# Layer 1 convolution input: RMS norm factor moved behind the gated projection, with the job order, gating handshake and tap schedule rearranged

A Trainium2 kernel in raw Bass, reviewed for correctness before it was run.

## The reference

~~~python
import jax, jax.numpy as jnp
from jax import lax
import numpy as np
D_MODEL = 1024
BATCH = 1
SEQ = 512
DEPTH = 2
DEC_BATCH = 8
DEC_SEQ = 1
PAST_LEN = 1024
PAGE_SIZE = 128
SB_HEADS = 8
SB_HEAD_DIM = 64
D_SB = SB_HEADS * SB_HEAD_DIM
Q_BLOCK = 128
SB_BIAS_INIT = -7.0
POOL_WINDOWS = (2, 4, 8, 16)
N_POOL_GROUPS = len(POOL_WINDOWS)
D_POOL = D_MODEL // 2
POOL_GD = D_POOL // N_POOL_GROUPS
POOL_HIST = max(POOL_WINDOWS) - 1
D_CONV = D_MODEL
CONV_WIDTH = 31
CONV_HIST = CONV_WIDTH - 1
N_EXPERT_GROUPS = 4
EXPERTS_PER_GROUP = 4
N_EXPERTS = N_EXPERT_GROUPS * EXPERTS_PER_GROUP
TOP_K_IN_GROUP = 2
D_EXPERT = D_MODEL // 2
D_PLE = 256
N_AB_LAYERS = (DEPTH + 1) // 2
N_C_LAYERS = DEPTH // 2
EPS = 1e-6
kernel_name = 'stickbreak_pool_conformer_hmoe_decoder_step'
def rmsnorm(x, g):
    xf = x.astype(jnp.float32)
    y = xf * lax.rsqrt(jnp.mean(xf * xf, axis=-1, keepdims=True) + EPS)
    return (y * g.astype(jnp.float32)).astype(x.dtype)
def layernorm(x, g, b):
    xf = x.astype(jnp.float32)
    mu = jnp.mean(xf, axis=-1, keepdims=True)
    xc = xf - mu
    y = xc * lax.rsqrt(jnp.mean(xc * xc, axis=-1, keepdims=True) + EPS)
    return (y * g.astype(jnp.float32) + b.astype(jnp.float32)).astype(x.dtype)
def sb_block(q, k, v, bias, q_pos, k_pos):
    z = jnp.einsum('bqhd,bkhd->bhqk', q, k, preferred_element_type=jnp.float32) * (SB_HEAD_DIM ** -0.5)
    z = z + bias.astype(jnp.float32)[None, :, None, None]
    causal = (k_pos[None, :] < q_pos[:, None])[None, None]
    log_stay = jnp.where(causal, jax.nn.log_sigmoid(-z), 0.0)
    between = lax.cumsum(log_stay, axis=3, reverse=True) - log_stay
    weight = jnp.where(causal, jnp.exp(jax.nn.log_sigmoid(z) + between), 0.0)
    return jnp.einsum('bhqk,bkhd->bqhd', weight.astype(v.dtype), v)
def sb_attention(q, k, v, bias, pos0):
    b, tq, h, dh = q.shape
    tk = k.shape[1]
    k_pos = jnp.arange(tk)
    q_pos = pos0 + jnp.arange(tq)
    if tq <= Q_BLOCK:
        return sb_block(q, k, v, bias, q_pos, k_pos)
    nb = tq // Q_BLOCK
    qb = q.reshape(b, nb, Q_BLOCK, h, dh).transpose(1, 0, 2, 3, 4)
    pb = q_pos.reshape(nb, Q_BLOCK)
    ob = lax.map(lambda a: sb_block(a[0], k, v, bias, a[1], k_pos), (qb, pb))
    return ob.transpose(1, 0, 2, 3, 4).reshape(b, tq, h, dh)
def multiscale_pool(u, hist, pos0):
    t = u.shape[1]
    xp = jnp.concatenate([hist.astype(u.dtype), u], axis=1)
    xf = xp.astype(jnp.float32)
    cs = jnp.concatenate([jnp.zeros_like(xf[:, :1]), jnp.cumsum(xf, axis=1)], axis=1)
    pos = pos0 + jnp.arange(t)
    outs = []
    for g, w in enumerate(POOL_WINDOWS):
        c = slice(g * POOL_GD, (g + 1) * POOL_GD)
        s = cs[:, POOL_HIST + 1:POOL_HIST + 1 + t, c] - cs[:, POOL_HIST + 1 - w:POOL_HIST + 1 - w + t, c]
        cnt = jnp.minimum(pos + 1, w).astype(jnp.float32)
        outs.append(s / cnt[None, :, None])
    pooled = jnp.concatenate(outs, axis=-1) - u.astype(jnp.float32)
    return pooled.astype(u.dtype), xp[:, -POOL_HIST:]
def conformer_conv(h, hist, w_in, w_dw, b_dw, ln_g, ln_b, w_out):
    a, g = jnp.split(h @ w_in, 2, axis=-1)
    u = a * jax.nn.sigmoid(g)
    up = jnp.concatenate([hist.astype(u.dtype), u], axis=1)
    y = lax.conv_general_dilated(up, w_dw[:, None, :].astype(up.dtype), window_strides=(1,), padding='VALID',
                                 dimension_numbers=('NWC', 'WIO', 'NWC'), feature_group_count=D_CONV) + b_dw
    y = jax.nn.silu(layernorm(y, ln_g, ln_b))
    return y @ w_out, up[:, -CONV_HIST:]
def hier_moe(x, w_rg, b_rg, w_re, b_re, w_gate, w_up, w_down):
    shp = x.shape
    xf = x.reshape(-1, D_MODEL)
    n = xf.shape[0]
    g_logits = (xf @ w_rg + b_rg).astype(jnp.float32)
    g_prob = jax.nn.softmax(g_logits, axis=-1)
    _, g_idx = lax.top_k(g_logits, 1)
    p_group = jnp.take_along_axis(g_prob, g_idx, axis=-1)
    e_logits = (xf @ w_re + b_re).astype(jnp.float32).reshape(n, N_EXPERT_GROUPS, EXPERTS_PER_GROUP)
    e_in = jnp.take_along_axis(e_logits, g_idx[:, :, None], axis=1)[:, 0]
    e_val, e_idx = lax.top_k(e_in, TOP_K_IN_GROUP)
    w_sel = jax.nn.softmax(e_val, axis=-1) * p_group
    expert_id = g_idx * EXPERTS_PER_GROUP + e_idx
    combine = jnp.sum(jax.nn.one_hot(expert_id, N_EXPERTS, dtype=jnp.float32) * w_sel[..., None], axis=1).astype(x.dtype)
    y = jnp.zeros_like(xf)
    for e in range(N_EXPERTS):
        hid = jax.nn.silu(xf @ w_gate[e]) * (xf @ w_up[e])
        y = y + combine[:, e:e + 1] * (hid @ w_down[e])
    return y.reshape(shp)
def per_layer_embedding(h, p, w_ple, w_pg, b_pg, g_pg):
    gate = jax.nn.sigmoid((rmsnorm(h, g_pg) @ w_pg + b_pg).astype(jnp.float32))
    return h + (gate * (p @ w_ple).astype(jnp.float32)).astype(h.dtype)
def trunk(x, p, pos0, past_k, past_v, pool_hist, conv_hist, prm):
    b, t, _ = x.shape
    h = x
    new_k, new_v, new_pool, new_conv = [], [], [], []
    for i in range(DEPTH):
        hn = rmsnorm(h, prm['norm_mix'][i])
        li = i // 2
        if i % 2 == 0:
            proj = hn @ prm['w_in_ab'][li]
            q = proj[..., :D_SB].reshape(b, t, SB_HEADS, SB_HEAD_DIM)
            k = proj[..., D_SB:2 * D_SB].reshape(b, t, SB_HEADS, SB_HEAD_DIM)
            v = proj[..., 2 * D_SB:3 * D_SB].reshape(b, t, SB_HEADS, SB_HEAD_DIM)
            u = proj[..., 3 * D_SB:]
            k_all = jnp.concatenate([past_k[li].astype(k.dtype), k], axis=1)
            v_all = jnp.concatenate([past_v[li].astype(v.dtype), v], axis=1)
            o_sb = sb_attention(q, k_all, v_all, prm['sb_bias'][li], pos0).reshape(b, t, D_SB)
            pooled, pool_state = multiscale_pool(u, pool_hist[li], pos0)
            o_pool = jnp.einsum('btgc,gcd->btgd', pooled.reshape(b, t, N_POOL_GROUPS, POOL_GD),
                                prm['w_pool'][li]).reshape(b, t, D_POOL) * prm['pool_scale'][li]
            mix = jnp.concatenate([o_sb, o_pool], axis=-1) @ prm['w_out_ab'][li]
            new_k.append(k)
            new_v.append(v)
            new_pool.append(pool_state)
        else:
            mix, conv_state = conformer_conv(hn, conv_hist[li], prm['w_in_c'][li], prm['w_dw'][li], prm['b_dw'][li],
                                             prm['ln_g_c'][li], prm['ln_b_c'][li], prm['w_out_c'][li])
            new_conv.append(conv_state)
        h = h + mix
        h = h + hier_moe(rmsnorm(h, prm['norm_ffn'][i]), prm['w_rg'][i], prm['b_rg'][i], prm['w_re'][i], prm['b_re'][i],
                         prm['w_gate_e'][i], prm['w_up_e'][i], prm['w_down_e'][i])
        h = per_layer_embedding(h, p[i], prm['w_ple'][i], prm['w_ple_gate'][i], prm['b_ple_gate'][i], prm['g_ple_gate'][i])
    y = rmsnorm(h, prm['norm_final'])
    return y, jnp.stack(new_k), jnp.stack(new_v), jnp.stack(new_pool), jnp.stack(new_conv)
def setup_inputs(seed: int = 0) -> dict:
    key = jax.random.key(seed)
    ks = iter(jax.random.split(key, 48))
    def nrm(shape, scale=1.0):
        return jax.random.normal(next(ks), shape, jnp.float32) * scale
    n_pages = PAST_LEN // PAGE_SIZE
    n_used = DEC_BATCH * n_pages
    n_phys = n_used + n_used // 4
    page_table = jax.random.permutation(next(ks), n_phys)[:n_used].reshape(DEC_BATCH, n_pages).astype(jnp.int32)
    return {
        'x_prompt': nrm((BATCH, SEQ, D_MODEL)),
        'x_sample': nrm((DEC_BATCH, DEC_SEQ, D_MODEL)),
        'p_prompt': nrm((DEPTH, BATCH, SEQ, D_PLE)),
        'p_sample': nrm((DEPTH, DEC_BATCH, DEC_SEQ, D_PLE)),
        'cache_k': nrm((N_AB_LAYERS, n_phys, PAGE_SIZE, SB_HEADS, SB_HEAD_DIM)),
        'cache_v': nrm((N_AB_LAYERS, n_phys, PAGE_SIZE, SB_HEADS, SB_HEAD_DIM)),
        'state_pool': nrm((N_AB_LAYERS, DEC_BATCH, POOL_HIST, D_POOL)),
        'state_conv': nrm((N_C_LAYERS, DEC_BATCH, CONV_HIST, D_CONV), 0.5),
        'page_table': page_table,
        'norm_mix': 1.0 + nrm((DEPTH, D_MODEL), 0.02),
        'norm_ffn': 1.0 + nrm((DEPTH, D_MODEL), 0.02),
        'norm_final': 1.0 + nrm((D_MODEL,), 0.02),
        'w_in_ab': nrm((N_AB_LAYERS, D_MODEL, 3 * D_SB + D_POOL), D_MODEL ** -0.5),
        'sb_bias': SB_BIAS_INIT + nrm((N_AB_LAYERS, SB_HEADS), 0.5),
        'w_pool': nrm((N_AB_LAYERS, N_POOL_GROUPS, POOL_GD, POOL_GD), POOL_GD ** -0.5),
        'pool_scale': 1.0 + nrm((N_AB_LAYERS, D_POOL), 0.02),
        'w_out_ab': nrm((N_AB_LAYERS, D_SB + D_POOL, D_MODEL), (D_SB + D_POOL) ** -0.5),
        'w_in_c': nrm((N_C_LAYERS, D_MODEL, 2 * D_CONV), D_MODEL ** -0.5),
        'w_dw': nrm((N_C_LAYERS, CONV_WIDTH, D_CONV), CONV_WIDTH ** -0.5),
        'b_dw': nrm((N_C_LAYERS, D_CONV), 0.02),
        'ln_g_c': 1.0 + nrm((N_C_LAYERS, D_CONV), 0.02),
        'ln_b_c': nrm((N_C_LAYERS, D_CONV), 0.02),
        'w_out_c': nrm((N_C_LAYERS, D_CONV, D_MODEL), D_CONV ** -0.5),
        'w_rg': nrm((DEPTH, D_MODEL, N_EXPERT_GROUPS), D_MODEL ** -0.5),
        'b_rg': nrm((DEPTH, N_EXPERT_GROUPS), 0.01),
        'w_re': nrm((DEPTH, D_MODEL, N_EXPERTS), D_MODEL ** -0.5),
        'b_re': nrm((DEPTH, N_EXPERTS), 0.01),
        'w_gate_e': nrm((DEPTH, N_EXPERTS, D_MODEL, D_EXPERT), D_MODEL ** -0.5),
        'w_up_e': nrm((DEPTH, N_EXPERTS, D_MODEL, D_EXPERT), D_MODEL ** -0.5),
        'w_down_e': nrm((DEPTH, N_EXPERTS, D_EXPERT, D_MODEL), D_EXPERT ** -0.5),
        'w_ple': nrm((DEPTH, D_PLE, D_MODEL), D_PLE ** -0.5),
        'w_ple_gate': nrm((DEPTH, D_MODEL, D_MODEL), D_MODEL ** -0.5),
        'b_ple_gate': nrm((DEPTH, D_MODEL), 0.02),
        'g_ple_gate': 1.0 + nrm((DEPTH, D_MODEL), 0.02),
    }
def reference(x_prompt, x_sample, p_prompt, p_sample, cache_k, cache_v, state_pool, state_conv, page_table,
              norm_mix, norm_ffn, norm_final, w_in_ab, sb_bias, w_pool, pool_scale, w_out_ab,
              w_in_c, w_dw, b_dw, ln_g_c, ln_b_c, w_out_c,
              w_rg, b_rg, w_re, b_re, w_gate_e, w_up_e, w_down_e,
              w_ple, w_ple_gate, b_ple_gate, g_ple_gate):
    prm = dict(norm_mix=norm_mix, norm_ffn=norm_ffn, norm_final=norm_final, w_in_ab=w_in_ab, sb_bias=sb_bias,
               w_pool=w_pool, pool_scale=pool_scale, w_out_ab=w_out_ab, w_in_c=w_in_c, w_dw=w_dw, b_dw=b_dw,
               ln_g_c=ln_g_c, ln_b_c=ln_b_c, w_out_c=w_out_c, w_rg=w_rg, b_rg=b_rg, w_re=w_re, b_re=b_re,
               w_gate_e=w_gate_e, w_up_e=w_up_e, w_down_e=w_down_e, w_ple=w_ple, w_ple_gate=w_ple_gate,
               b_ple_gate=b_ple_gate, g_ple_gate=g_ple_gate)
    bp = x_prompt.shape[0]
    n_ab = w_in_ab.shape[0]
    n_c = w_in_c.shape[0]
    empty_kv = jnp.zeros((n_ab, bp, 0, SB_HEADS, SB_HEAD_DIM), x_prompt.dtype)
    zero_pool = jnp.zeros((n_ab, bp, POOL_HIST, D_POOL), x_prompt.dtype)
    zero_conv = jnp.zeros((n_c, bp, CONV_HIST, D_CONV), x_prompt.dtype)
    y_prompt, k_prompt, v_prompt, pool_prompt, conv_prompt = trunk(
        x_prompt, p_prompt, 0, empty_kv, empty_kv, zero_pool, zero_conv, prm)
    db, n_pages = page_table.shape
    past_len = n_pages * PAGE_SIZE
    past_k = cache_k[:, page_table].reshape(n_ab, db, past_len, SB_HEADS, SB_HEAD_DIM)
    past_v = cache_v[:, page_table].reshape(n_ab, db, past_len, SB_HEADS, SB_HEAD_DIM)
    y_sample, k_sample, v_sample, pool_sample, conv_sample = trunk(
        x_sample, p_sample, past_len, past_k, past_v, state_pool, state_conv, prm)
    return (y_prompt, y_sample, k_prompt, v_prompt, pool_prompt, conv_prompt, k_sample, v_sample, pool_sample, conv_sample)
_drawn_inputs = setup_inputs
def setup_inputs(seed=0):
    import zlib
    import numpy as np
    out = dict(_drawn_inputs(seed))
    spreads = {}
    factors = {'norm_final': 8.038,
     'sb_bias': 27.992,
     'ln_g_c': 3.764,
     'ln_b_c': 3.519,
     'b_rg': 4.049,
     'b_re': 5.4,
     'b_ple_gate': 23.265,
     'g_ple_gate': 22.88,
     'cache_k': 8.0,
     'cache_v': 8.0}
    for name, (base, spread) in spreads.items():
        noise = np.random.default_rng([zlib.crc32(name.encode()), seed]).standard_normal(out[name].shape)
        drawn = base * np.exp(spread * noise) if base else spread * noise
        out[name] = __import__('jax').numpy.asarray(drawn.astype(out[name].dtype))
    for name, factor in factors.items():
        out[name] = (out[name] * factor).astype(out[name].dtype)
    return out
~~~

## The kernel before

This version passed the check below.

Parts that the change does not touch are left out, as marked.

~~~python
from contextlib import ExitStack
import concourse.bass as bass
from concourse import mybir
ALU = mybir.AluOpType
ACT = mybir.ActivationFunctionType
F32 = mybir.dt.float32
R32 = mybir.dt.float32r
I32 = mybir.dt.int32
AX = mybir.AxisListType.X
P = 128
D = 1024
KT = D // P
TP, TS = 512, 8
T = TP + TS
HALF = T // 2
RT, NRT = 104, 5
SBH, DH = 8, 64
PAGES, PAGE = 8, 128
KEYS = 8
PIECES = 4
SUB = PAGE // KEYS
N_PHYS = 80
DPOOL, PW = 512, (2, 4, 8, 16)
HIST = 15
CW, CHIST = 31, 30
NG, NPG = 4, 4
NE = NG * NPG
F = 512
FT = F // P
DPLE = 256
EPS = 1e-6
CAP = 128
BLK = 5
EXTRA = (2 * T - 1) // CAP
UNUSED = float(1 << 20)
RING = 6
HU = 2048
NHU = 6 * NE
PAD = 16
CPAD = 30
EARLY = 15
PAIRS = 16
CONV_DVE = 5
GATHERS = 3
MULT = 1.0 / D
G_MIX, G_FFN, G_FIN, B_DW, LN_G, LN_B, B_PG, G_PG, P_SC = 0, 16, 32, 40, 48, 56, 64, 80, 96
N_PRM = 100
def unit_plan():
    units = [("w_in_ab", c) for c in (0, 1, 3, 2)]
    units += [("k", b) for b in range(TS)] + [("v", b) for b in range(TS)]
    units += [("w_out_ab", c) for c in range(2)]
    first_expert = []
    for layer in range(2):
        if layer:
            units += [("w_in_c", c) for c in (0, 2, 1, 3)] + [("w_out_c", c) for c in range(2)]
        first_expert.append(len(units))
        units += [("gate", layer, 0), ("up", layer, 0)]
        for e in range(1, NE):
            units += [("gate", layer, e), ("up", layer, e), ("down", layer, e - 1)]
# ... lines 60 to 63 left out
UNITS, FIRST_EXPERT = unit_plan()
UNIT = {u: n for n, u in enumerate(UNITS)}
SLOT = [n % RING for n in range(len(UNITS))]
# ... lines 67 to 76 left out
def dense_plan():
    order = [("x", i, "dve") for i in range(5)] + [("params", 0, "dve")]
    def norm(i):
        order.append(("norm", i, "act"))
    def moe(layer):
# ... lines 82 to 87 left out
        order.extend(("pT", (layer, i), "act") for i in range(2))
        for m in range(KT):
            order.append(("pvalue", (layer, m), "dve"))
            if m >= 4:
                order.append(("combine", (layer, m - 4), "dve"))
        order.append(("combine", (layer, 4), "dve"))
    def ple(layer):
        order.append(("pgate", (layer, 0), "dve"))
        norm(2 if layer == 0 else 5)
        order.extend(("pgate", (layer, m), "dve") for m in range(1, KT))
    norm(0)
    order += [("q", m, "act") for m in range(4)] + [("qrow", 0, "act")]
    order += [("k", m, "act") for m in range(4)] + [("krow", i, "act") for i in range(3)]
    order += [("u", m, "act") for m in range(4)] + [("srow", 0, "act"), ("urow", 0, "dve")]
    order += [("v", i, "act") for i in range(3)]
    order += [("poolproj", m, "dve") for m in range(4)] + [("wout", m, "dve") for m in range(KT)]
    moe(0)
    ple(0)
    norm(3)
    order += [("chist", i, "dve") for i in range(2)]
    for m in range(KT):
        order += [("cg", m, "act"), ("ca", m, "dve")]
    order += [("crow", 0, "act"), ("csrow", 0, "act")]
    order += [("convp", CONV_DVE, "act")]
    for m in range(CONV_DVE, KT):
        order += [("convp", m + 1, "act")] if m + 1 < KT else []
        order += [("conv", m, "act")]
    order += [("mean", 0, "act"), ("var", 0, "act")]
    order += [("woutc", m, "dve") for m in range(KT)]
    moe(1)
    ple(1)
    norm(6)
    order += [("y", i, "act") for i in range(5)]
    jobs, drains = {}, {"act": 0, "dve": 0}
    for n, (name, i, engine) in enumerate(order):
        drains[engine] += 1
        jobs[(name, i)] = (n, engine, drains[engine])
    return jobs
JOBS = dense_plan()
BY_NUMBER = sorted(JOBS.values())
def decoder_step(nc, a, out):
    with ExitStack() as ctx:
        def sb(name, shape, dt=F32):
            return ctx.enter_context(nc.sbuf_tensor(name, shape, dt))
        def sb_parts(name, shape):
            with nc.sbuf_tensor(name, shape, F32) as whole:
# ... lines 134 to 136 left out
        def sem(name):
            return ctx.enter_context(nc.semaphore(name))
        x_rows = [nc.dram_tensor(f"x_rows{i}", (T, D), F32, kind="Internal").ap() for i in range(2)]
        y_rows = [nc.dram_tensor(f"y_rows{i}", (2 * T, D), F32, kind="Internal").ap() for i in range(2)]
        w_rows = [nc.dram_tensor(f"w_rows{i}", (2, T), F32, kind="Internal").ap() for i in range(2)]
        q_rows = nc.dram_tensor("q_rows", (TS, 512), F32, kind="Internal").ap()
        ps = ctx.enter_context(nc.psum_tensor("ps", [P, 8, 512], F32))
# ... lines 144 to 517 left out
        def _(pool):
# ... lines 519 to 607 left out
            for layer in range(2):
# ... lines 609 to 689 left out
                if layer == 0:
                    pool.wait_ge(s_filled, JOBS[("combine", (layer, 4))][0] + 1)
                    hs = a["state_conv"][0].rearrange("(g b) r c -> g (b r) c", g=2)
                    for g in range(2):
                        pool.dma_start(ch_rows[:, g, :], hs[g]).then_inc(s_cin, 16)
                    h_wait(pool, "ple0", KT - 1)
                    pool.memset(cu[:, :, 0:CPAD], 0.0).then_inc(s_cuz, 1)
                    pool.wait_ge(s_drained["act"], JOBS[("csrow", 0)][2])
# ... lines 698 to 709 left out
        def _(act):
# ... lines 711 to 723 left out
            def copy_out(name, i, dst, src_of):
                s = drain_wait(act, name, i)
                nc.scalar.activation(dst, src_of(s), ACT.Copy).then_inc(s_drained["act"], 1)
            def halves(s):
                return s[:, :, 0:HALF]
            def square(q, k, src):
                if k >= 2:
                    act.wait_ge(s_sqadd, 8 * q + k - 1)
                nc.scalar.activation(sq[:, k % 2, 0:T], src[:, k, :], ACT.Square).then_inc(s_sq, 1)
            def norm(i, upd, squared=0):
                for k in range(squared, KT):
                    h_wait(act, upd, k)
                    square(i + (i > 3), k, hT)
                s = drain_wait(act, "norm", i)
                nc.scalar.activation(rms[:].rearrange("p (a b) -> p a b", a=2), halves(s), ACT.Sqrt,
                                     bias=eps[:], scale=MULT).then_inc(s_drained["act"], 1)
            act.wait_ge(s_const, 1)
            norm(0, "x")
# ... lines 742 to 764 left out
            for h in range(SBH):
                zb, eb = zs3[h % 3], ex[:, h % 2, :]
                act.wait_ge(s_zf, h + 1)
                if h >= 3:
                    act.wait_ge(s_pv, h - 2)
                nc.scalar.activation(zb, z, ACT.Identity, bias=sbb[:, h:h + 1], scale=DH ** -0.5).then_inc(s_zs, 1)
                act.wait_ge(s_ab, h + 1)
                link(nc.scalar.activation(eb, eb, ACT.Exp))
                nc.scalar.activation(eb, eb, ACT.Ln, bias=one[:], scale=1.0).then_inc(s_ln, 1)
                if h:
                    weights(h - 1)
                if h == 0:
                    act.wait_ge(s_za, 1)
                    link(nc.scalar.activation(flat(zl), flat(zl), ACT.Exp))
                    nc.scalar.activation(flat(zl), flat(zl), ACT.Ln, bias=one[:], scale=1.0).then_inc(s_zw, 1)
                if h == 1:
                    act.wait_ge(s_za, 2)
                    nc.scalar.activation(flat(zz), flat(zz), ACT.Exp).then_inc(s_zw, 1)
            weights(SBH - 1)
            act.wait_ge(s_vout, 32)
            for layer in range(2):
                upd, i = ("wout", 1) if layer == 0 else ("woutc", 4)
                act.wait_ge(s_rc, layer + 1)
                for k in range(KT):
                    h_wait(act, upd, k)
                    square(i + (i > 3), k, hT)
                    nc.scalar.activation(hg[:, k, :], hT[:, k, :], ACT.Copy,
                                         scale=prm[:, G_FFN + 8 * layer + k:G_FFN + 8 * layer + k + 1]).then_inc(s_hg, 1)
                copy_out("logits", layer, two(lparts), halves)
                norm(i, upd, squared=KT)
                act.wait_ge(s_rtok, layer + 1)
                for i in range(NRT):
                    s = drain_wait(act, "rows", (layer, i))
                    par = i % 2
                    seen = (3 if par == 0 else 2) * layer + i // 2
                    if seen:
                        act.wait_ge(s_xr[par], 16 * seen)
                    nc.scalar.activation(xr[:, par, :].rearrange("p (a b) -> p a b", a=2), s[0:RT, :, :],
                                         ACT.Copy, scale=rs[:, 21, i:i + 1]).then_inc(s_drained["act"], 1)
                    act.wait_ge(s_drained["act"], JOBS[("rows", (layer, i))][2])
                    act.dma_start(x_rows[layer][i * RT:(i + 1) * RT, :], xr[:, par, :]).then_inc(s_xr[par], 16)
# ... lines 806 to 810 left out
                def high_part(hu0, j, free=True):
# ... lines 812 to 816 left out
                    at = HU * (hu0 % 2)
                    nc.scalar.activation(high[hu0 % 4], unit(n)[:, at:at + HU], ACT.Copy).then_inc(s_hi, 1)
                def turn_tokens(e, base=NE * layer):
                    act.wait_ge(s_xtf, base + e + 1)
                    nc.scalar.activation(xgT_r, ps[:, 6:8, :].rearrange("p a (k c) -> p (a k) c", c=CAP),
                                         ACT.Copy).then_inc(s_xt, 1)
                def result(e, par, j, base=NE * layer):
                    act.wait_ge(s_hused, half_units("down", layer, e))
# ... lines 825 to 828 left out
                def expert_step(e0, j, last=False, base=NE * layer):
# ... lines 830 to 846 left out
                    nc.scalar.activation(hidT_r, ps[:, 4, :].rearrange("p (k c) -> p k c", c=CAP),
                                         ACT.Copy).then_inc(s_ht, 1)
                act.wait_ge(s_filled, JOBS[("rows", (layer, NRT - 1))][0] + 1)
                high_part(0, 0, free=False)
# ... lines 851 to 868 left out
                with act.If(more > 0):
                    with act.Fori(0, EXTRA) as n:
                        column = act.value_load(extra[0:1, 0, bass.ds(n, 1)], min_val=0, max_val=NE * BLK - 1)
                        with act.If(column > 0):
                            act.wait_ge(o["xtf"], n + 1)
                            nc.scalar.activation(xgT, ps[:, 6:8, :].rearrange("p a (k c) -> p (a k) c", c=CAP),
                                                 ACT.Copy).then_inc(o["xt"], 1)
                            act.wait_ge(o["guf"], n + 1)
                            nc.scalar.activation(sil, ps[:, 0, :], ACT.Silu).then_inc(o["sil"], 1)
                            act.wait_ge(o["htf"], n + 1)
                            nc.scalar.activation(hidT, ps[:, 4, :].rearrange("p (k c) -> p k c", c=CAP),
                                                 ACT.Copy).then_inc(o["ht"], 1)
                s = drain_wait(act, "pT", (layer, 0))
                nc.scalar.activation(pT[:, :, 0:TP], s, ACT.Copy).then_inc(s_drained["act"], 1)
                s = drain_wait(act, "pT", (layer, 1))
                nc.scalar.activation(pT[:, :, TP:T], s[:, 0, 0:16].rearrange("p (k c) -> p k c", k=2),
                                     ACT.Copy).then_inc(s_drained["act"], 1)
                def gate_high(q):
                    if q == 1:
# ... lines 888 to 891 left out
                    w, hi, lo = gate_half(layer, q)
                    nc.scalar.activation(hi, w, ACT.Copy).then_inc(s_whi, 1)
                gate_high(0)
                act.wait_ge(s_wload, 48 * (layer + 1))
                y0 = unit(UNIT[("y", layer, 0)])
                for i in range(4):
                    act.wait_ge(s_yg[i], 32 * (layer + 1))
                    nc.scalar.activation(y0[:, i * D:(i + 1) * D], y0[:, i * D:(i + 1) * D], ACT.Copy,
                                         scale=w128[:, 0, i:i + 1]).then_inc(s_ya, 1)
                act.wait_ge(s_yg[4], 16 * (layer + 1))
                nc.scalar.activation(y8[:, 0, :], y8[:, 0, :], ACT.Copy, scale=w8[:, 0:1]).then_inc(s_ya, 1)
                for k in range(KT):
                    h_wait(act, f"moe{layer}", k)
                    nc.scalar.activation(gx_hi[:, k, :], hT[:, k, 0:TP], ACT.Copy,
                                         scale=prm[:, G_PG + 8 * layer + k:G_PG + 8 * layer + k + 1]).then_inc(s_xhi, 1)
                    if k in (1, 2):
                        square(2 if layer == 0 else 6, k - 1, hT)
# ... lines 909 to 911 left out
                act.wait_ge(s_gpf, 2 * layer + 1)
                s = slot(JOBS[("pgate", (layer, 0))][0])
                nc.scalar.activation(part, s[:, 1, :], ACT.Copy).then_inc(s_gpart, 1)
                norm(2 if layer == 0 else 5, f"moe{layer}", squared=KT)
                for m in range(KT):
                    if m == 4:
                        act.wait_ge(s_gpf, 2 * layer + 2)
                        s = slot(JOBS[("pgate", (layer, 4))][0])
                        nc.scalar.activation(part, s[:, 1, :], ACT.Copy).then_inc(s_gpart, 1)
                    act.wait_ge(s_drained["dve"], JOBS[("pgate", (layer, m))][2])
                    nc.scalar.activation(sig[:, m % 2, :], sig[:, m % 2, :], ACT.Sigmoid,
                                         bias=prm[:, B_PG + 8 * layer + m:B_PG + 8 * layer + m + 1]
                                         ).then_inc(s_gsig, 1)
                    if m in (1, 3):
                        gate_high(m // 2 + 2)
                    if m >= 2:
                        h_wait(act, f"ple{layer}", m - 2)
                        square(3 if layer == 0 else 7, m - 2, hT)
                if layer:
                    break
                norm(3, "ple0", squared=KT - 2)
                for m in range(KT):
                    s = drain_wait(act, "cg", m)
                    if m >= 2:
                        act.wait_ge(s_cu, m - 1)
                    nc.scalar.activation(two(csig[:, m % 2, :]), halves(s), ACT.Sigmoid).then_inc(s_drained["act"], 1)
                copy_out("crow", 0, two(c_row), lambda s: s[0:CHIST, :, :])
                copy_out("csrow", 0, two(cs_row), lambda s: s[0:TS, :, :])
                act.wait_ge(s_fold, 1)
                def pair_weights(m):
                    k = m - CONV_DVE
                    for r in range(PAIRS):
                        if k:
                            act.wait_ge(s_dused, PAIRS * (k - 1) + r + 1)
                        nc.scalar.activation(diag[:, r, 0:64], fold64, ACT.Copy, scale=wdw[:, m, 2 * r:2 * r + 1])
                        if r < PAIRS - 1:
                            nc.scalar.activation(diag[:, r, 64:P], fold64, ACT.Copy,
                                                 scale=wdw[:, m, 2 * r + 1:2 * r + 2]).then_inc(s_diag, 1)
                        else:
                            nc.scalar.activation(diag[:, r, 64:P], fold64, ACT.Copy, scale=0.0)
                            nc.scalar.activation(dlast[:, k, :], ident[:], ACT.Copy,
                                                 scale=wdw[:, m, CW - 1:CW]).then_inc(s_diag, 1)
                def pair_sums(m):
                    copy_out("convp", m, pairs[m % 2], lambda s: s)
                def folded(m):
                    s = drain_wait(act, "conv", m)
                    nc.scalar.activation(acc[:, m, 0:TP], s[:, 0, :], ACT.Identity,
                                         bias=prm[:, B_DW + m:B_DW + m + 1], scale=1.0).then_inc(s_drained["act"], 1)
                pair_weights(CONV_DVE)
                for m in range(CONV_DVE, KT):
# ... lines 962 to 966 left out
                folded(KT - 1)
                s = drain_wait(act, "mean", 0)
                nc.scalar.activation(two(rms[:]), halves(s), ACT.Copy, scale=MULT).then_inc(s_drained["act"], 1)
                for k in range(KT):
                    act.wait_ge(s_xc, k + 1)
                    square(4, k, acc)
                s = drain_wait(act, "var", 0)
                nc.scalar.activation(two(rms[:]), halves(s), ACT.Sqrt, bias=eps[:], scale=MULT).then_inc(s_drained["act"], 1)
                for k in range(KT):
                    act.wait_ge(s_lnx, k + 1)
                    nc.scalar.activation(xnT[:, k, :], acc[:, k, :], ACT.Silu, bias=prm[:, LN_B + k:LN_B + k + 1],
                                         scale=prm[:, LN_G + k:LN_G + k + 1]).then_inc(s_silu, 1)
            norm(6, "ple1", squared=KT - 2)
            for i in range(5):
# ... lines 981 to 985 left out
        def _(dve):
            steps = [0]
            v = nc.vector
            def link(ins):
                steps[0] += 1
                ins.then_inc(s_dve, 1)
                dve.wait_ge(s_dve, steps[0])
            def halves(s):
                return s[:, :, 0:HALF]
            def two(t):
                return t.rearrange("p (a b) -> p a b", a=2)
            def add_square(q, k):
                if k:
                    dve.wait_ge(s_sq, 8 * q + k + 1)
                    if k >= 2:
                        dve.wait_ge(s_sqadd, 8 * q + k)
                    v.tensor_tensor(rstd[:], sq[:, 0, 0:T] if k == 1 else rstd[:], sq[:, k % 2, 0:T], ALU.add
                                    ).then_inc(s_sqadd, 2 if k == 1 else 1)
            def norm(i, upd, gain, added=0):
                for k in range(added, KT):
                    add_square(i + (i > 3), k)
                dve.wait_ge(s_drained["act"], JOBS[("norm", i)][2])
                link(v.reciprocal(rstd[:], rms[:]))
                for k in range(KT):
                    h_wait(dve, upd, k)
                    v.scalar_tensor_tensor(xnT[:, k, :], hT[:, k, :], prm[:, gain + k:gain + k + 1], rstd[:],
                                           ALU.mult, ALU.mult).then_inc(s_xn, 1)
            dve.wait_ge(s_part, 1)
            link(v.tensor_scalar(part_of[:], part_of[:], SUB - 1, None, ALU.bitwise_and))
# ... lines 1015 to 1017 left out
            for i in range(4):
                s = drain_wait(dve, "x", i)
                v.tensor_copy(hT[:, 2 * i:2 * i + 2, 0:TP], s).then_inc(s_drained["dve"], 1)
            s = drain_wait(dve, "x", 4)
            v.tensor_copy(hT[:, :, TP:T], s[:, 0, 0:KT * TS].rearrange("p (k c) -> p k c", k=KT)
                          ).then_inc(s_drained["dve"], 1)
            s = drain_wait(dve, "params", 0)
            v.tensor_copy(prm[:], s[:, 1, 0:N_PRM])
            v.tensor_copy(wdw[:].rearrange("p k c -> p (k c)"), s[:, 1, 128:128 + KT * CW]
# ... lines 1027 to 1161 left out
            for layer in range(2):
# ... lines 1163 to 1323 left out
                def gate_low_tokens(k):
                    dve.wait_ge(s_xhi, KT * layer + k + 1)
                    v.scalar_tensor_tensor(gate_low(layer)[:, k, :], hT[:, k, 0:TP],
                                           prm[:, G_PG + 8 * layer + k:G_PG + 8 * layer + k + 1],
                                           gx_hi[:, k, :].bitcast(F32), ALU.mult, ALU.subtract).then_inc(s_xn, 1)
                def gated(m):
                    dve.wait_ge(s_gsig, KT * layer + m + 1)
                    dve.wait_ge(s_drained["dve"], JOBS[("pvalue", (layer, m))][2])
                    link(v.tensor_tensor(gv[:, m % 2, :], sig[:, m % 2, :], gvp[:, m, :], ALU.mult))
                    v.tensor_tensor(hT[:, m, :], hT[:, m, :], gv[:, m % 2, :], ALU.add).then_inc(s_h, 1)
                def add_block(i):
                    s = drain_wait(dve, "combine", (layer, i))
                    n = P if i < 4 else TS
                    h = hT[:, :, i * P:i * P + n]
# ... lines 1338 to 1340 left out
                for m in range(KT):
                    s = drain_wait(dve, "pvalue", (layer, m))
                    v.tensor_copy(two(gvp[:, m, :]), halves(s)).then_inc(s_drained["dve"], 1)
                    if m == 1:
                        gate_low_half(0)
# ... lines 1346 to 1355 left out
                    add_square(2 if layer == 0 else 6, k)
                gate_low_half(1)
                dve.wait_ge(s_drained["act"], JOBS[("norm", 2 if layer == 0 else 5)][2])
                link(v.reciprocal(rgate, rms[:]))
                for m in range(KT):
                    s = drain_wait(dve, "pgate", (layer, m))
                    v.tensor_tensor(sig[:, m % 2, :], s.rearrange("p a b -> p (a b)")[:, 0:T], rgate, ALU.mult
                                    ).then_inc(s_drained["dve"], 1)
                    if m:
                        gated(m - 1)
                    if m in (2, 3):
                        gate_low_half(m)
                    if m >= 4:
                        add_square(3 if layer == 0 else 7, m - 4)
                gated(KT - 1)
                add_square(3 if layer == 0 else 7, KT - 4)
                if layer:
                    break
                norm(3, "ple0", G_MIX + 8, added=KT - 3)
                for i in range(2):
                    s = drain_wait(dve, "chist", i)
                    for k in range(4):
                        c3 = chs[:, 4 * i + k, :].rearrange("p (b r) -> p b r", b=TS)
                        ins = v.tensor_copy(c3[:, :, 0:CHIST],
                                            s[:, k // 2, 240 * (k % 2):240 * (k % 2) + 240].rearrange(
                                                "p (b r) -> p b r", b=TS))
                    ins.then_inc(s_drained["dve"], 1)
                dve.wait_ge(s_cuz, 1)
                def taps(first, last):
                    for n in range(first, last):
                        m, c = n // CW, n % CW
                        x, tap, y = cu[:, m, c:c + TP], wdw[:, m, c:c + 1], acc[:, m, 0:TP]
                        if c == 0:
                            link(v.tensor_scalar(y, x, tap, prm[:, B_DW + m:B_DW + m + 1], ALU.mult, ALU.add))
                        else:
                            link(v.scalar_tensor_tensor(y, x, tap, y, ALU.mult, ALU.add))
                        if c == CW - 1:
                            dve.sem_inc(s_acc, 1)
                def sample_sums(m):
                    link(v.tensor_tensor(cprod.rearrange("p (b r) -> p b r", b=TS),
                                         chs[:, m, :].rearrange("p (b r) -> p b r", b=TS),
                                         wdw[:, m, :].unsqueeze(1).broadcast_to([P, TS, CW]), ALU.mult))
                    link(v.tensor_reduce(acc[:, m, TP:T], cprod.rearrange("p (b r) -> p b r", b=TS), AX, ALU.add))
                    link(v.tensor_scalar(acc[:, m, TP:T], acc[:, m, TP:T], prm[:, B_DW + m:B_DW + m + 1], None, ALU.add))
                for m in range(KT):
                    s = drain_wait(dve, "ca", m)
                    dve.wait_ge(s_drained["act"], JOBS[("cg", m)][2])
                    link(v.tensor_tensor(cu[:, m, CPAD:CPAD + HALF], csig[:, m % 2, 0:HALF], s[:, 0, 0:HALF], ALU.mult))
                    link(v.tensor_tensor(cu[:, m, CPAD + HALF:CPAD + TP], csig[:, m % 2, HALF:TP],
                                         s[:, 1, 0:TP - HALF], ALU.mult))
                    c3 = chs[:, m, :].rearrange("p (b r) -> p b r", b=TS)
                    v.tensor_tensor(c3[:, :, CHIST], csig[:, m % 2, TP:T], s[:, 1, TP - HALF:HALF], ALU.mult
                                    ).then_inc(s_drained["dve"], 1)
                    dve.wait_ge(s_drained["dve"], JOBS[("ca", m)][2])
                    dve.sem_inc(s_cu, 1)
                    if m:
                        taps(EARLY * (m - 1), EARLY * m)
                    sample_sums(m)
                taps(EARLY * (KT - 1), CONV_DVE * CW)
                dve.wait_ge(s_drained["act"], JOBS[("mean", 0)][2])
                for k in range(KT):
                    v.tensor_tensor(acc[:, k, :], acc[:, k, :], rms[:], ALU.subtract).then_inc(s_xc, 1)
                dve.wait_ge(s_drained["act"], JOBS[("var", 0)][2])
                link(v.reciprocal(rstd[:], rms[:]))
                for k in range(KT):
                    v.tensor_tensor(acc[:, k, :], acc[:, k, :], rstd[:], ALU.mult).then_inc(s_lnx, 1)
                for m in range(KT):
                    add_to_h("woutc", m, m)
                    if m:
                        add_square(5, m - 1)
                    if m == 4:
                        router_weights(1)
                add_square(5, KT - 1)
            norm(6, "ple1", G_FIN, added=KT - 3)
        @block.tensor
        def _(pe):
            mm = nc.tensor.matmul
            def tr(dst, src, n):
                return nc.tensor.transpose(dst, src, ident[0:n, 0:n])
            def filled(ins):
                ins.then_inc(s_filled, 1)
            xn_seen = [0]
            def xn_wait(k):
                pe.wait_ge(s_xn, 8 * xn_seen[0] + k + 1)
            sq_seen = [0]
            def square_sums(name, i):
                s = fill_wait(pe, name, i)
                pe.wait_ge(s_sqadd, 8 * (sq_seen[0] + 1))
                for half in range(2):
                    ins = mm(s[:, half, 0:HALF], ones[:], rstd[:, half * HALF:(half + 1) * HALF], start=True, stop=True)
                filled(ins)
                sq_seen[0] += 1
            def channels(name, i, w, n, src=xnT, wait=None):
                s = fill_wait(pe, name, i)
                for k in range(n):
                    if wait:
# ... lines 1452 to 1457 left out
            for i in range(4):
                pe.wait_ge(*((s_in, 16) if i < 2 else (s_rest, 32)))
                s = fill_wait(pe, "x", i)
                for k in range(2):
                    for t in range(4):
                        ins = tr(s[:, k, t * P:(t + 1) * P], x_tok[:, t, (2 * i + k) * P:(2 * i + k + 1) * P], P)
                filled(ins)
            s = fill_wait(pe, "x", 4)
            for k in range(KT):
                ins = tr(s[:, 0, k * TS:(k + 1) * TS], x_smp[:, k * P:(k + 1) * P], TS)
            filled(ins)
            s = fill_wait(pe, "params", 0)
            pe.wait_ge(s_in2, 16 * 12)
            tr(s[:, 1, 0:N_PRM], prm_rows, N_PRM)
# ... lines 1472 to 1480 left out
            project("q", 0, wait=xn_wait)
            s = fill_wait(pe, "qrow", 0)
            pe.wait_ge(s_drained["act"], JOBS[("q", 3)][2])
            for m in range(4):
# ... lines 1485 to 1487 left out
            for i in range(3):
                s = fill_wait(pe, "krow", i)
                if not i:
                    pe.wait_ge(s_drained["act"], JOBS[("k", 3)][2])
# ... lines 1492 to 1497 left out
            project("u", 3)
            s = fill_wait(pe, "srow", 0)
            pe.wait_ge(s_drained["act"], JOBS[("u", 3)][2])
            for m in range(4):
                ins = tr(s[0:TS, 0, m * P:(m + 1) * P], up[:, m, PAD + TP:PAD + T], P)
            filled(ins)
            s = fill_wait(pe, "urow", 0)
            pe.wait_ge(s_hist, 16)
            for m in range(4):
# ... lines 1507 to 1511 left out
            for i in range(3):
                s = fill_wait(pe, "v", i)
                for b in range(2 if i < 2 else 1):
                    t = 2 * i + b
# ... lines 1516 to 1607 left out
            for layer in range(2):
# ... lines 1609 to 1747 left out
                pe.wait_ge(s_y, NE * (layer + 1))
                s = fill_wait(pe, "pT", (layer, 0))
                pe.wait_ge(s_pin[0], 16 * (layer + 1))
                for k in range(2):
                    for t in range(4):
                        ins = tr(s[:, k, t * P:(t + 1) * P], p_tok[:, t, k * P:(k + 1) * P], P)
                filled(ins)
                s = fill_wait(pe, "pT", (layer, 1))
                pe.wait_ge(s_pin[1], 16 * (layer + 1))
                for k in range(2):
# ... lines 1758 to 1763 left out
                def turn_rows(i):
                    s = fill_wait(pe, "combine", (layer, i))
                    pe.wait_ge(s_yc, NRT * layer + i + 1)
                    for d in range(KT):
# ... lines 1768 to 1777 left out
                def gate_products(m):
                    s = fill_wait(pe, "pgate", (layer, m))
                    pe.wait_ge(s_wlo, 4 * layer + m // 2 + 1)
                    _, hi, lo = gate_half(layer, m // 2)
# ... lines 1782 to 1795 left out
                        ins = mm(s[g:g + 32, 1, :], xs[:, k, :], w_view(n)[:, k, :], start=(k < 4), stop=(k >= 4))
                    ins.then_inc(s_gpf, 1)
                def fold_samples(s, m):
                    pe.wait_ge(s_gpart, 2 * layer + m // 4 + 1)
                    filled(mm(s[:, 1, 0:TS], part[:, (m % 4) * P:(m % 4 + 1) * P], fold[:, 0:TS], start=True, stop=True))
                for c in range(2):
                    first = gate_products(4 * c)
                    gate_samples(first, c)
                    second = gate_products(4 * c + 1)
                    fold_samples(first, 4 * c)
                    if not c:
                        square_sums("norm", 2 if layer == 0 else 5)
                    fold_samples(second, 4 * c + 1)
                    for m in (4 * c + 2, 4 * c + 3):
                        fold_samples(gate_products(m), m)
                xn_seen[0] += 1
                if layer:
                    break
                square_sums("norm", 3)
                pe.wait_ge(s_cin, 32)
                for i in range(2):
                    s = fill_wait(pe, "chist", i)
                    for k in range(4):
                        for g in range(2):
                            off = 240 * (k % 2) + 120 * g
                            ins = tr(s[:, k // 2, off:off + 120], ch_rows[:, g, (4 * i + k) * P:(4 * i + k + 1) * P], 120)
                    filled(ins)
                for m in range(KT):
                    na, ng = UNIT[("w_in_c", m // 4)], UNIT[("w_in_c", 2 + m // 4)]
                    unit_wait(pe, ng)
                    cols = slice((m % 4) * P, (m % 4 + 1) * P)
                    channels("cg", m, w_view(ng)[:, :, cols], KT, wait=xn_wait)
                    unit_wait(pe, na)
                    channels("ca", m, w_view(na)[:, :, cols], KT)
                xn_seen[0] += 1
                pe.wait_ge(s_cu, KT)
                s = fill_wait(pe, "crow", 0)
                for k in range(KT):
                    ins = tr(s[0:CHIST, k // 4, (k % 4) * P:(k % 4 + 1) * P], cu[:, k, TP:TP + CPAD], P)
                filled(ins)
                s = fill_wait(pe, "csrow", 0)
                for k in range(KT):
                    c3 = chs[:, k, :].rearrange("p (b r) -> p b r", b=TS)
                    ins = tr(s[0:TS, k // 4, (k % 4) * P:(k % 4 + 1) * P], c3[:, :, CHIST], P)
                filled(ins)
                def pair_products(m):
                    k = m - CONV_DVE
                    s = fill_wait(pe, "convp", m)
                    for r in range(PAIRS):
                        pe.wait_ge(s_diag, PAIRS * k + r + 1)
                        width = TP if r < PAIRS - 1 else TP - 1
                        for i in range(2):
                            rows = slice(64 * i, 64 * i + 64)
# ... lines 1849 to 1853 left out
                def fold_pairs(m):
                    s = fill_wait(pe, "conv", m)
                    pe.wait_ge(s_drained["act"], JOBS[("convp", m)][2])
                    for first in (1, 0):
# ... lines 1858 to 1864 left out
                for m in range(CONV_DVE, KT):
                    if m + 1 < KT:
                        pair_products(m + 1)
                    fold_pairs(m)
                s = fill_wait(pe, "mean", 0)
                pe.wait_ge(s_acc, CONV_DVE - 1)
                for k in (*range(CONV_DVE - 1), *range(CONV_DVE, KT), CONV_DVE - 1):
# ... lines 1872 to 1878 left out
                filled(ins)
                s = fill_wait(pe, "var", 0)
                for k in range(KT):
                    pe.wait_ge(s_sq, 8 * sq_seen[0] + k + 1)
# ... lines 1883 to 1896 left out
            for i in range(5):
                s = fill_wait(pe, "y", i)
                rows = P if i < 4 else TS
                for k in range(KT):
# ... lines 1901 to 1903 left out
_INS = ['x_prompt', 'x_sample', 'p_prompt', 'p_sample', 'cache_k', 'cache_v', 'state_pool', 'state_conv', 'page_table',
# ... lines 1905 to 1907 left out
_OUTS = [('y_prompt', (1, 512, 1024)), ('y_sample', (8, 1, 1024)), ('k_prompt', (1, 1, 512, 8, 64)),
# ... lines 1909 to 1911 left out
def kernel(**inputs):
# ... lines 1913 to 1918 left out
    for name in _INS:
        x = _np.ascontiguousarray(inputs[name])
        arrays[f"in_{name}"] = x
        a[name] = nc.dram_tensor(f"in_{name}", x.shape, _mybir.dt.from_np(x.dtype), kind="ExternalInput").ap()
    for name, shape in _OUTS:
        out[name] = nc.dram_tensor(f"out_{name}", shape, _mybir.dt.float32, kind="ExternalOutput").ap()
# ... lines 1925 to 1928 left out
~~~

## The change

The projection of the convolution layer no longer waits for the RMS norm. The scalar engine writes `hT` times the gain into `xnT` as each channel block of the layer 0 embedding update finishes, so the first gate product can start early. The vector engine applies `rstd` to the gate sums before the sigmoid, and once more to the sigmoid before multiplying by the value half. The history transposes move into the projection loop, and `EARLY` is retuned to balance the vector engine.

~~~diff
--- before.py
+++ after.py
@@ -37,9 +37,9 @@
 HU = 2048
 NHU = 6 * NE
 PAD = 16
 CPAD = 30
-EARLY = 15
+EARLY = 13
 PAIRS = 16
 CONV_DVE = 5
 GATHERS = 3
 MULT = 1.0 / D
@@ -102,12 +102,15 @@
     order += [("v", i, "act") for i in range(3)]
     order += [("poolproj", m, "dve") for m in range(4)] + [("wout", m, "dve") for m in range(KT)]
     moe(0)
     ple(0)
-    norm(3)
-    order += [("chist", i, "dve") for i in range(2)]
     for m in range(KT):
-        order += [("cg", m, "act"), ("ca", m, "dve")]
+        order.append(("cg", m, "dve"))
+        if not m:
+            norm(3)
+        order.append(("ca", m, "dve"))
+        if not m:
+            order += [("chist", i, "dve") for i in range(2)]
     order += [("crow", 0, "act"), ("csrow", 0, "act")]
     order += [("convp", CONV_DVE, "act")]
     for m in range(CONV_DVE, KT):
         order += [("convp", m + 1, "act")] if m + 1 < KT else []
@@ -781,8 +784,11 @@
                     act.wait_ge(s_za, 2)
                     nc.scalar.activation(flat(zz), flat(zz), ACT.Exp).then_inc(s_zw, 1)
             weights(SBH - 1)
             act.wait_ge(s_vout, 32)
+            def mixed(k):
+                nc.scalar.activation(xnT[:, k, :], hT[:, k, :], ACT.Copy,
+                                     scale=prm[:, G_MIX + 8 + k:G_MIX + 9 + k]).then_inc(s_xn, 1)
             for layer in range(2):
                 upd, i = ("wout", 1) if layer == 0 else ("woutc", 4)
                 act.wait_ge(s_rc, layer + 1)
                 for k in range(KT):
@@ -926,16 +932,20 @@
                         gate_high(m // 2 + 2)
                     if m >= 2:
                         h_wait(act, f"ple{layer}", m - 2)
                         square(3 if layer == 0 else 7, m - 2, hT)
+                        if not layer:
+                            mixed(m - 2)
                 if layer:
                     break
-                norm(3, "ple0", squared=KT - 2)
+                for k in range(KT - 2, KT):
+                    h_wait(act, "ple0", k)
+                    square(3, k, hT)
+                    mixed(k)
+                norm(3, "ple0", squared=KT)
                 for m in range(KT):
-                    s = drain_wait(act, "cg", m)
-                    if m >= 2:
-                        act.wait_ge(s_cu, m - 1)
-                    nc.scalar.activation(two(csig[:, m % 2, :]), halves(s), ACT.Sigmoid).then_inc(s_drained["act"], 1)
+                    act.wait_ge(s_drained["dve"], JOBS[("cg", m)][2])
+                    nc.scalar.activation(csig[:, m % 2, :], csig[:, m % 2, :], ACT.Sigmoid).then_inc(s_csig, 1)
                 copy_out("crow", 0, two(c_row), lambda s: s[0:CHIST, :, :])
                 copy_out("csrow", 0, two(cs_row), lambda s: s[0:TS, :, :])
                 act.wait_ge(s_fold, 1)
                 def pair_weights(m):
@@ -1370,10 +1380,13 @@
                 gated(KT - 1)
                 add_square(3 if layer == 0 else 7, KT - 4)
                 if layer:
                     break
-                norm(3, "ple0", G_MIX + 8, added=KT - 3)
-                for i in range(2):
+                for k in range(KT - 3, KT):
+                    add_square(3, k)
+                dve.wait_ge(s_drained["act"], JOBS[("norm", 3)][2])
+                link(v.reciprocal(rstd[:], rms[:]))
+                def history(i):
                     s = drain_wait(dve, "chist", i)
                     for k in range(4):
                         c3 = chs[:, 4 * i + k, :].rearrange("p (b r) -> p b r", b=TS)
                         ins = v.tensor_copy(c3[:, :, 0:CHIST],
@@ -1397,21 +1410,31 @@
                                          wdw[:, m, :].unsqueeze(1).broadcast_to([P, TS, CW]), ALU.mult))
                     link(v.tensor_reduce(acc[:, m, TP:T], cprod.rearrange("p (b r) -> p b r", b=TS), AX, ALU.add))
                     link(v.tensor_scalar(acc[:, m, TP:T], acc[:, m, TP:T], prm[:, B_DW + m:B_DW + m + 1], None, ALU.add))
                 for m in range(KT):
+                    s = drain_wait(dve, "cg", m)
+                    v.tensor_tensor(two(csig[:, m % 2, :]), halves(s), two(rstd[:]), ALU.mult
+                                    ).then_inc(s_drained["dve"], 1)
+                    if m:
+                        sample_sums(m - 1)
+                    dve.wait_ge(s_csig, m + 1)
+                    link(v.tensor_tensor(csig[:, m % 2, :], csig[:, m % 2, :], rstd[:], ALU.mult))
                     s = drain_wait(dve, "ca", m)
-                    dve.wait_ge(s_drained["act"], JOBS[("cg", m)][2])
                     link(v.tensor_tensor(cu[:, m, CPAD:CPAD + HALF], csig[:, m % 2, 0:HALF], s[:, 0, 0:HALF], ALU.mult))
                     link(v.tensor_tensor(cu[:, m, CPAD + HALF:CPAD + TP], csig[:, m % 2, HALF:TP],
                                          s[:, 1, 0:TP - HALF], ALU.mult))
                     c3 = chs[:, m, :].rearrange("p (b r) -> p b r", b=TS)
                     v.tensor_tensor(c3[:, :, CHIST], csig[:, m % 2, TP:T], s[:, 1, TP - HALF:HALF], ALU.mult
                                     ).then_inc(s_drained["dve"], 1)
                     dve.wait_ge(s_drained["dve"], JOBS[("ca", m)][2])
                     dve.sem_inc(s_cu, 1)
-                    if m:
+                    if not m:
+                        for i in range(2):
+                            history(i)
+                        dve.wait_ge(s_drained["dve"], JOBS[("chist", 1)][2])
+                    else:
                         taps(EARLY * (m - 1), EARLY * m)
-                    sample_sums(m)
+                sample_sums(KT - 1)
                 taps(EARLY * (KT - 1), CONV_DVE * CW)
                 dve.wait_ge(s_drained["act"], JOBS[("mean", 0)][2])
                 for k in range(KT):
                     v.tensor_tensor(acc[:, k, :], acc[:, k, :], rms[:], ALU.subtract).then_inc(s_xc, 1)
@@ -1810,24 +1833,28 @@
                         fold_samples(gate_products(m), m)
                 xn_seen[0] += 1
                 if layer:
                     break
-                square_sums("norm", 3)
-                pe.wait_ge(s_cin, 32)
-                for i in range(2):
-                    s = fill_wait(pe, "chist", i)
-                    for k in range(4):
-                        for g in range(2):
-                            off = 240 * (k % 2) + 120 * g
-                            ins = tr(s[:, k // 2, off:off + 120], ch_rows[:, g, (4 * i + k) * P:(4 * i + k + 1) * P], 120)
-                    filled(ins)
                 for m in range(KT):
                     na, ng = UNIT[("w_in_c", m // 4)], UNIT[("w_in_c", 2 + m // 4)]
                     unit_wait(pe, ng)
                     cols = slice((m % 4) * P, (m % 4 + 1) * P)
                     channels("cg", m, w_view(ng)[:, :, cols], KT, wait=xn_wait)
+                    if not m:
+                        square_sums("norm", 3)
                     unit_wait(pe, na)
                     channels("ca", m, w_view(na)[:, :, cols], KT)
+                    if m:
+                        continue
+                    pe.wait_ge(s_cin, 32)
+                    for i in range(2):
+                        s = fill_wait(pe, "chist", i)
+                        for k in range(4):
+                            for g in range(2):
+                                off = 240 * (k % 2) + 120 * g
+                                ins = tr(s[:, k // 2, off:off + 120],
+                                         ch_rows[:, g, (4 * i + k) * P:(4 * i + k + 1) * P], 120)
+                        filled(ins)
                 xn_seen[0] += 1
                 pe.wait_ge(s_cu, KT)
                 s = fill_wait(pe, "crow", 0)
                 for k in range(KT):
~~~

## The check

The check is the build for the chip, then a run in the instruction-level simulator with its race detector on. The run must end, and the outputs must be finite and agree with the reference within bounds. The ways it can end:

A. it passes
B. a data race: two accesses to the same memory (SBUF, PSUM or DRAM) that nothing orders, a PSUM bank conflict among them
C. a semaphore race: a wait that different increments can meet, or an increment or clear that is not ordered with a wait and can change what the wait sees
D. deadlock or hang: instructions wait on each other for ever, whether the build finds the cycle, the simulator stops, or the run times out
E. NaN or inf turns up in an output or on the way
F. wrong values: finite, but they differ from the reference by more than the check allows
G. a read of memory that was never written or still holds another tile's data, or an access out of bounds
H. the build refuses the kernel: no space, an operand or instruction that the hardware rules do not allow, or a check of the builder such as low-precision accumulation
I. the chip stops the program with an error

## The review, before the run

**Algebra.** `rstd` is per token and sits on the free axis, so it commutes with the channel contraction. The new value is `a*rstd*sigmoid(g*rstd)`, equal to the old one. The gain slice `G_MIX + 8 + k:G_MIX + 9 + k` matches the old `G_MIX + 8`. Everything stays fp32.

**`s_xn`, now raised by two engines.** Norm 0 gives 1..8, `gate_low_tokens` of layer 0 gives 9..16, and `mixed` gives 17..24.
- `mixed(0)` follows `h_wait(act, "ple0", 0)`. That needs `pgate` 0 drained, which needs PE past the waits up to 16. The DVE increments therefore all come first.
- Layer 1's DVE increments follow `s_xhi` from ACT, so they come after 24.
- PE's `xn_seen` is 2 for `cg`, so it waits for 17..24. Counts agree.

**Job order against code.** The plan is cg0, norm3, ca0, chist0, chist1, cg1, ca1 and so on.
- PE fills in exactly that order.
- DVE drains cg0, ca0, chist0, chist1, cg1, ca1.
- ACT drains norm2, norm3, crow.
- The number of jobs is unchanged, so later slot numbers do not shift.

**Deadlock.** If slots rotate over four bank pairs, chist1 reuses cg0's slot. DVE drains cg0 after norm3, which PE has already filled. `square_sums("norm", 3)` needs squares 0..7, which depend only on `pgate` work issued before cg0. `square(3, 7)` waits for `s_sqadd` 30, which is `add_square(3, 5)`, and that needs square 5 from the m = 7 trip. No cycle appears. The hidden ring-release code could still wait on a moved job, but a release after `pgate` would be natural.

**`csig`.** DVE writes it and raises the cg drain. ACT waits on that exact count, applies the sigmoid in place and raises `s_csig`. DVE waits for m + 1. Reuse at m + 2 comes after DVE's own reads, closed by the wait on `JOBS[("ca", m)]`. Removing the ACT wait on `s_cu` is therefore sound.

**`rstd`.** PE reads the square sums before norm3 is drained, and the reciprocal follows that drain with a `link`. It must now stay live through all eight trips. No visible instruction writes it before the `var` reciprocal. `cprod` is a view whose storage is not shown; if it were carved from `rstd`, values would be wrong.

**History and samples.** chist1 is awaited at m = 0, and `sample_sums(m - 1)` runs after `ca` of m - 1. The column `CHIST` and columns `0:CHIST` are disjoint. `ch_rows` is read later than before, but its load waits on the sample combine, which suggests it shares storage with a buffer used before that, not with `cu` or `csig`.

**Taps.** The loop reaches tap 91 and the tail does 91..154, so `s_acc` still totals 5. The fourth increment, at tap 123, falls after `sample_sums(KT - 1)`, so the mean's wait for 4 still covers all sample columns.

**PSUM.** Gate and value sums are read by DVE and norm3 by ACT, in separate jobs guarded by the fill and drain counts. The PSUM page of the Trainium skill asks for ordering by bank and quadrant, and these counts supply it.

**Least trust.** `mixed(0)` writes `xnT` while PE still runs later `gate_products`. If `gate_low(0)` or `gx_hi` lived in `xnT`, that would be a race. The layer argument and the exact 16 KiB size suggest `gate_low` sits in the weight ring. The `cu` memset waiting for ple0 suggests `cu` hosts a gate buffer. `xnT` is probably free.

The second doubt is `s_csig`. No hunk declares it and no visible old line uses it, so it must already exist in the hidden declarations. Otherwise the build stops at once.

The visible orderings all close; only hidden storage and that declaration remain.

A 0.62, B 0.13, C 0.03, D 0.04, E 0.01, F 0.06, G 0.01, H 0.09, I 0.01.

Forecast: A

## The result

The version passed the check. It also gave the right result on a Trainium2 chip.

## An earlier try

An earlier version of this change failed with a data race:

~~~text
RaceCondition: Single-core race (core 0)
READ(arena) without proper synchronization with prior op WRITE(arena) which is DVE instruction #492, but this READ is only synchronized with DVE instructions through #491.
Prior Instruction I-3213 : DVE TensorCopy wait:S[s_filled]>=78 out=[dt.float32@arena_set+4336:[[16100, 128], [31, 8], [1, 30]]] in=[dt.float32@ps_set+1024:[[4096, 128], [1, 240]]] 
Current Instruction I-3224 : DVE TensorTensor out=[dt.float32@arena_set+15616:[[16100, 128], [1, 248]]] in=[dt.float32@arena_set+4336:[[16100, 128], [1, 248]], dt.float32@wdw_set:[[248, 128], [0, 8], [1, 31]]] op=AluOpType.mult  update:S[s_dve]++1
~~~

From that version to this one:

~~~diff
--- before.py
+++ after.py
@@ -1424,18 +1424,19 @@
                                          s[:, 1, 0:TP - HALF], ALU.mult))
                     c3 = chs[:, m, :].rearrange("p (b r) -> p b r", b=TS)
                     v.tensor_tensor(c3[:, :, CHIST], csig[:, m % 2, TP:T], s[:, 1, TP - HALF:HALF], ALU.mult
                                     ).then_inc(s_drained["dve"], 1)
                     dve.wait_ge(s_drained["dve"], JOBS[("ca", m)][2])
                     dve.sem_inc(s_cu, 1)
                     if not m:
                         for i in range(2):
                             history(i)
+                        dve.wait_ge(s_drained["dve"], JOBS[("chist", 1)][2])
                     else:
                         taps(EARLY * (m - 1), EARLY * m)
                 sample_sums(KT - 1)
                 taps(EARLY * (KT - 1), CONV_DVE * CW)
                 dve.wait_ge(s_drained["act"], JOBS[("mean", 0)][2])
                 for k in range(KT):
                     v.tensor_tensor(acc[:, k, :], acc[:, k, :], rms[:], ALU.subtract).then_inc(s_xc, 1)
                 dve.wait_ge(s_drained["act"], JOBS[("var", 0)][2])
                 link(v.reciprocal(rstd[:], rms[:]))
~~~

## Which parts matter

Each of these was run through the same check:

- the change without its part at lines 930 to 937 (from `if layer:`) of the kernel before: deadlocked ("DeadlockException: Deadlock detected! / simulate(): machine quiescent with 45 timeline(s) still parked — deadlock: /   core 0 I-1598: parked on SemWait { wait: SyncWait { sync_type: semaphore, id: 118, ant_name: Some("s_filled"), wait_mode: sem_ge_imm, wait_value: Some(76), wait_reg: None }, receive_overhead_ns: 8 }")
- the change without its part at lines 1814 to 1830 (from `square_sums("norm", 3)`) of the kernel before: failed with a data race ("PsumBankConflict: PSUM bank conflict (core 0): PE WRITE(ps) and the earlier DVE READ(ps) both use PSUM bank 0, partitions 0-31, and nothing orders them: the earlier instruction is DVE instruction #489 and engine PE is only synchronized with DVE instructions through #487. Two engines may not access one 2048-byte PSUM bank within the same 32-partition quadrant at the same time, reads included and whether or not their bytes overlap (here partitions 0-127 on DVE and 0-127 on PE): the bank is one single-ported RAM per partition and the hardware does not arbit")

## Why

**History columns of `chs`.** The earlier try lacked only `dve.wait_ge(s_drained["dve"], JOBS[("chist", 1)][2])`, and it failed here.
- The racing read takes `wdw_set` with no offset, so it is the product in `sample_sums(0)` on `chs[:, 0, :]`. The write at the same arena offset is the first copy of `history(0)`.
- In the kernel before, both `chist` jobs were drained ahead of `ca` 0. The wait on `JOBS[("ca", m)]` therefore covered the history too.
- The new plan puts `chist` after `ca` 0, so that count stops short of the copies. The report shows it: synchronised through #491, while the copy is #492.
- Both accesses are on the vector engine. The Trainium skill's VectorE page says the pipeline drain does not make a same-engine read after write safe. The stale reads it measured came in the very next vector instruction, and one instruction in between removed them. Here several stand between, so the report shows a missing order, not a stale value seen.
- The added wait uses the count raised by the last copy of `history(1)`, and the race is gone.

**Fill order on PE.** `s_filled` is one running count, so PE must fill in the order of `dense_plan`. The report puts `chist` 0's wait at 78, hence `cg` 0, `norm` 3, `ca` 0, `chist` 0, `chist` 1 are jobs 74 to 78. The run with the old PE order kept failed with a bank conflict. Counted out:
- PE fills `norm` 3, `chist` 0, `chist` 1, which carries the count from 74 to 77.
- DVE takes 77 as `ca` 0 being ready and reads its slot, although PE has not yet filled it.
- If #492 is the first history copy in that run as well, then #489 is the first `cu` product, reading `s[:, 0, 0:HALF]`. #487 is the `cg` 0 drain. PE's write to bank 0 is then the late `ca` 0 fill. The body of `fill_wait` is not shown, so the slot rotation is inferred.

**Who raises `s_xn`.** DVE no longer writes `xnT` for this norm, so `mixed` on ACT must supply the third group of eight. PE has `xn_seen` at 2 and waits for 17 to 24.
- The run without the ACT part deadlocked. That part begins at the line where the `mixed` calls in the loop are inserted, so none of them run and `s_xn` stays at 16.
- On ACT, `norm(3, "ple0", ...)` drains job 75 and so waits for `s_filled` at 76, the value printed.
- On PE, `channels("cg", 0, ...)` stands before `square_sums("norm", 3)` and waits for `s_xn` at 17. ACT waits for PE, and PE waits for an increment that nobody makes. The printed line names no engine, so placing it on ACT rests on the number 76.

**Order between the two producers of `s_xn`.** `mixed(0)` follows `h_wait(act, f"ple{layer}", m - 2)`. That residual add follows the drain of `pgate` 0, which follows the `gate_low_tokens` increments if, as `xn_seen` implies, lines left out of `gate_products` wait for them. The counts then cannot mix, and the run reported no semaphore race.

**`csig` in place.** DVE's write raises the `cg` drain, ACT waits on that exact count, and DVE waits on `s_csig` at m + 1. Two trips later DVE overwrites the half only after its own wait on `JOBS[("ca", m)]`, so ACT's old wait on `s_cu` is not needed. Dropping the `s_csig` wait would leave the second multiply by `rstd` unordered against the sigmoid (not run).

**Numerics.** `rstd` is per token and commutes with the channel sum, so `a*rstd*sigmoid(g*rstd)` is unchanged. It must stay intact through all eight trips, and the next visible write is the `var` reciprocal.

**Not settled.** The runs removed whole parts, not single lines. The change of `EARLY` to 13 was not run alone. The storage behind `cprod`, `gx_hi` and `gate_low` is left out. The pass shows that it does not clash with the early writes to `xnT` or the longer life of `rstd`, but not by how much room.

## On a chip

This version also gave the right result on a Trainium2 chip, by the stated result. The simulator pass alone would leave real timing open. The PSUM page says that colliding accesses raise an error and can return wrong data on hardware, which is what the fill and drain counts must prevent under any timing.

## The review in hindsight

The forecast was right. Three steps decided it, and each matches a run. "PE fills in exactly that order" is the property whose loss gave the bank conflict. "PE's `xn_seen` is 2 for `cg`, so it waits for 17..24" is the count whose loss gave the deadlock. "chist1 is awaited at m = 0" is the one line that separates this version from the racing try.

The last of these was passed over too quickly. The review did not say why a wait on the same engine is needed there, nor that the old order got the same cover free from the `ca` wait. The job order in the diff shows it: both `chist` drains moved from before `ca` 0 to after it.

The place named as deserving the least trust, `mixed(0)` writing `xnT` while gate products still run, turned out safe. The doubt about `s_csig` being declared is closed by the build going through. Both could only be guessed at from the lines shown, and the review said so.

## What to carry to other kernels

When jobs that share one running count are reordered, compare the plan with the order in which every producer and consumer walks it. A wait for a number says only how many jobs are done, not which. A wait that used to cover an earlier write by its place in the count may stop covering it after the move, and on VectorE that matters even when writer and reader are on the same engine. When an increment moves from one engine to another, recount the whole group against its waiter.
